# A change to a kernel

A Trainium2 kernel in Tile for eight cores. Each change is traced through the code before it is run; then its result is given, and at the end why.

## The inputs

From the reference program:

~~~python
D_MODEL = 1024
BATCH = 1
SEQ = 128
DEPTH = 1
DEC_BATCH = 1
DEC_SEQ = 512
PAST_LEN = 128
GRID_W = 64
CONV_WIDTH = D_MODEL // 2
DN_HEADS = 4
DN_DK = (D_MODEL // 2) // DN_HEADS
DN_DV = (D_MODEL // 2) // DN_HEADS
DN_KEY = DN_HEADS * DN_DK
DN_VAL = DN_HEADS * DN_DV
CHUNK = 64
D_FF = 2816
N_MOD = 9
EPS = 1e-6
PROJ_DIM = 3 * CONV_WIDTH + 2 * DN_KEY + 2 * DN_VAL + 4 * DN_HEADS
SPLITS = [CONV_WIDTH, 2 * CONV_WIDTH, 3 * CONV_WIDTH,
          3 * CONV_WIDTH + 2 * DN_KEY + DN_VAL,
          3 * CONV_WIDTH + 2 * DN_KEY + 2 * DN_VAL]
kernel_name = "hybrid_conv_gdn_macaron_diffusion_step"
_drawn_inputs = setup_float32
def setup_float32(seed: int = 0) -> dict:
    key = jax.random.key(0)
    ks = jax.random.split(key, 24)
    nrm = lambda k, shape, s: jax.random.normal(k, shape, jnp.float32) * s
    gain = lambda k, shape: 1.0 + 0.02 * jax.random.normal(k, shape, jnp.float32)
    dt = jnp.exp(jax.random.uniform(ks[15], (DEPTH, 2, DN_HEADS), jnp.float32,
                                    np.log(1e-3), np.log(1e-1)))
    return {
        "x_prompt": nrm(ks[0], (BATCH, SEQ, D_MODEL), 1.0),
        "x_sample": nrm(ks[1], (DEC_BATCH, DEC_SEQ, D_MODEL), 1.0),
        "state_dn_fwd": nrm(ks[2], (DEC_BATCH, DEPTH, DN_HEADS, DN_DK, DN_DV), 1.0),
        "state_dn_bwd": nrm(ks[3], (DEC_BATCH, DEPTH, DN_HEADS, DN_DK, DN_DV), 1.0),
        "c": nrm(ks[4], (DEC_BATCH, D_MODEL), 1.0),
        "c_ctx": nrm(ks[5], (D_MODEL,), 1.0),
        "w_ada": nrm(ks[6], (DEPTH, D_MODEL, N_MOD * D_MODEL), 0.5 * D_MODEL ** -0.5),
        "b_ada": nrm(ks[7], (DEPTH, N_MOD * D_MODEL), 0.02),
        "norm_ffn1": gain(ks[8], (DEPTH, D_MODEL)),
        "w_ffn1_in": nrm(ks[9], (DEPTH, D_MODEL, 2 * D_FF), D_MODEL ** -0.5),
        "w_ffn1_out": nrm(ks[10], (DEPTH, D_FF, D_MODEL), D_FF ** -0.5),
        "norm_mix": gain(ks[11], (DEPTH, D_MODEL)),
        "w_mix_in": nrm(ks[12], (DEPTH, D_MODEL, PROJ_DIM), D_MODEL ** -0.5),
        "conv_w": nrm(ks[13], (DEPTH, 3, CONV_WIDTH), 3 ** -0.5),
        "dn_conv_w": nrm(ks[14], (DEPTH, 3, 2 * DN_KEY + DN_VAL), 3 ** -0.5),
        "dn_a_log": jnp.log(jax.random.uniform(ks[16], (DEPTH, 2, DN_HEADS), jnp.float32, 1.0, 16.0)),
        "dn_dt_bias": dt + jnp.log(-jnp.expm1(-dt)),
        "dn_norm": gain(ks[17], (DEPTH, DN_DV)),
        "w_mix_out": nrm(ks[18], (DEPTH, CONV_WIDTH + DN_VAL, D_MODEL), (CONV_WIDTH + DN_VAL) ** -0.5),
        "norm_ffn2": gain(ks[19], (DEPTH, D_MODEL)),
        "w_ffn2_in": nrm(ks[20], (DEPTH, D_MODEL, 2 * D_FF), D_MODEL ** -0.5),
        "w_ffn2_out": nrm(ks[21], (DEPTH, D_FF, D_MODEL), D_FF ** -0.5),
        "norm_final": gain(ks[22], (D_MODEL,)),
    }
def setup_float32(seed=0):
    import zlib
    import numpy as np
    out = dict(_drawn_inputs(seed))
    spreads = {}
    factors = {'state_dn_bwd': 2.887,
     'norm_ffn1': 8.0,
     'dn_norm': 64.0,
     'norm_ffn2': 21.738,
     'norm_final': 7.935}
    for name, (base, spread) in spreads.items():
        noise = np.random.default_rng([zlib.crc32(name.encode()), seed]).standard_normal(out[name].shape)
        drawn = base * np.exp(spread * noise) if base else spread * noise
        out[name] = __import__('jax').numpy.asarray(drawn.astype(out[name].dtype))
    for name, factor in factors.items():
        out[name] = (out[name] * factor).astype(out[name].dtype)
    return out
def setup_inputs():
    return {k: jnp.asarray(v).astype(jnp.bfloat16) for k, v in setup_float32(0).items()}
~~~

## The kernel

This version passes the check below. Parts that the changes do not touch are left out, as marked.

~~~python
import numpy as np
import concourse.bass as bass
from concourse import mybir
from concourse.libnrt import PhysicalAddress, get_dma_mask_from_physical, logical_to_physical_core_id
BF = mybir.dt.bfloat16
F32 = mybir.dt.float32
AF = mybir.ActivationFunctionType
OP = mybir.AluOpType
AX = mybir.AxisListType
ALL8 = ("core_a", "core_b", "hbm")
ds = bass.ds
EPS = 1e-6
def input_shard_spec():
    return {
        "w_ada": (None, ALL8, None),
        "c": (None, ALL8),
        "c_ctx": (ALL8,),
        "w_ffn1_out": (None, ALL8, None),
        "w_ffn2_out": (None, ALL8, None),
        "state_dn_fwd": (None, None, ("core_a", "core_b"), None, None),
        "state_dn_bwd": (None, None, ("core_a", "core_b"), None, None),
    }
def _tables():
# ... lines 24 to 33 left out
    for s in range(7):
        b = 1 << s
        for n in range(64 // b):
            for z in range(2):
                m = (i // (2 * b) == n) & ((i // b) % 2 == 1 - z)
                o = 256 + (2 * s + z) * 64 + n * b
                st[:, o : o + b] = -1.0 * m[:, None]
    own = np.zeros((128, 144), np.float32)
    own[i, 64 + i % 16] = 1.0
    sel = np.zeros((8, 128, 6), np.float32)
    for r in range(8):
# ... lines 45 to 50 left out
        sel[r, :, 5] = -d
    return msk.reshape(2, 128, 256), st, sel, own
def kernel(tc, ins, outs):
    nc = tc.nc
    V, S, P, G = nc.vector, nc.scalar, nc.tensor, nc.gpsimd
# ... lines 56 to 62 left out
    with ExitStack() as st:
# ... lines 64 to 69 left out
        def T(shape, dt, name, tag=None):
            return sb.tile(shape, dt, name=name, tag=tag or name)
        def W(shape, dt, tag):
            return wk.tile(shape, dt, name=tag, tag=tag, bufs=1 if tag[0] in "nc" else 2)
        def iv_ps():
            return mmp.tile([128, 512], F32, name="mmps", tag="mmps")
        def fl_ps():
            return flp.tile([128, 512], F32, name="flps", tag="flps")
        turn = [0]
        def mm_ps():
            turn[0] = (turn[0] + 1) % 6
            return iv_ps() if turn[0] % 3 else fl_ps()
        mm6 = mm_ps
        def tr_ps():
            return trp.tile([128, 1024], BF, name="trps", tag="trps")
        ada1r = T([128, 8, 32], F32, "ada1r")
        lab = T([128, 640], F32, "lab")
        ada2t = T([128, 8, 112], F32, "ada2t")
        a2f = ada2t[:].rearrange("p r f -> p (r f)")
        ada_r = [ada1r[:], a2f[:, 0:384].rearrange("p (r f) -> p r f", r=8), a2f[:, 384:896].rearrange("p (r f) -> p r f", r=8)]
        ADA = ((0, 16), (16, 40), (40, 72))
        abl = T([16, 8, 2, 80], BF, "abl")
        abr = abl[:]
        orecv = lab[:].rearrange("p (r t) -> p r t", r=8)
        land = T([128, 5120], BF, "land")
        PC = ((0, 3), (3, 6), (6, 8))
        f1r = [land[:, 640 * a : 640 * b].rearrange("p (r m t) -> p r m t", r=8, m=b - a) for a, b in PC]
        f2r = land[:].rearrange("p (b f) -> p b f", b=5)
        samp = T([128, 3, 514], BF, "samp")
        prm = T([128, 3, 130], BF, "prm")
        uh = T([128, 10, 4, 66], BF, "uh")
        str_ = T([128, 8, 128], BF, "str")
        hT = T([128, 8, 8, 80], BF, "hT")
        h3a = hT
        fin = [
            (t_[0:80, 0 : 8 * n].rearrange("p (r f) -> p r f", r=8), o_, n)
            for t_, o_, n in (
                (hT[:].rearrange("p a b c -> p (a b c)"), 0, 640),
                (uh[:].rearrange("p a b c -> p (a b c)"), 640, 320),
                (samp[:].rearrange("p a b -> p (a b)"), 960, 64),
            )
        ]
# ... lines 112 to 118 left out
        gsc = T([128, 2], BF, "gsc")
        own = T([128, 144], BF, "own")
        rows = T([80, 128], BF, "rows")
        rows2 = T([46, 128], BF, "rows2")
        S.preload_act_table_set("natural_log_exp_and_others")
        pid = nc.partition_id()
        hreg = nc.s_assert_within(pid >> 1, 0, 3)
        dreg = pid & 1
        S.dma_start(out=cc2[:, 1:2], in_=ins["c"][:, :].rearrange("o p -> p o"))
        S.dma_start(out=cc2[:, 0:1], in_=ins["c_ctx"][:].rearrange("(p o) -> p o", o=1))
        S.dma_start(out=wa[:, 0:1024], in_=ins["w_ada"][0, :, 0:1024])
        S.dma_start(out=wa[:, 1024:2048], in_=ins["w_ada"][0, :, 1024:2048])
        nc.sync.dma_start(out=xo[16:80, :], in_=ins["x_sample"][0, ds(pid * 64, 64), :])
        nc.sync.dma_start(out=xo[0:16, :], in_=ins["x_prompt"][0, ds(pid * 16, 16), :])
        csf = T([128, 2], F32, "csf")
        S.activation(csf[:], cc2[:], AF.Exp, scale=-1.0)
        nc.sync.dma_start(out=idf[:], in_=t_id[:, :])
        nc.sync.dma_start(out=rows[0:72, :], in_=ins["b_ada"][0].rearrange("(r f) -> r f", f=128))
        G.dma_start(out=rows[72:80, :], in_=ins["norm_ffn1"][0].rearrange("(r f) -> r f", f=128))
        G.memset(uh[:, 0:10:9], 0.0)
        cols_at = {"b": 0, "n1": 72}
        def load_rows2():
            r0 = 0
            for nm, src, n in (
                ("n2", ins["norm_mix"][0].rearrange("(r f) -> r f", f=128), 8),
                ("n3", ins["norm_ffn2"][0].rearrange("(r f) -> r f", f=128), 8),
                ("nf", ins["norm_final"][:].rearrange("(r f) -> r f", f=128), 8),
                ("cw", ins["conv_w"][0].rearrange("t (r f) -> (t r) f", f=128), 12),
                ("dn", ins["dn_norm"][:, :], 1),
                ("dc", ins["dn_conv_w"][0].rearrange("t (j h f) -> (t j) h f", j=3, h=4)[:, ds(hreg, 1), :].rearrange(
                    "a h f -> a (h f)"), 9),
            ):
                G.dma_start(out=rows2[r0 : r0 + n, :], in_=src)
                cols_at[nm] = 80 + r0
                r0 += n
        paced = []
        def dep(b_, a_, why="pace"):
            tc.add_manual_dep(
                b_.ins, a_.ins.name,
                mybir.DependencyInfo(mybir.DependencyClass.Sync, mybir.DependencyReason.DATA), reason=why,
            )
        def pdma(out, in_, gate=None):
            b_ = nc.sync.dma_start(out=out, in_=in_)
            if gate is not None:
                dep(b_, gate)
            if len(paced) >= 2:
                dep(b_, paced[-2])
            paced.append(b_)
        def ffn_tiles(nm, tag):
            t_ = T([128, 9216], BF, nm, tag)
            return (t_[:, 0:6144].rearrange("p (k a f) -> p k a f", k=8, a=2),
                    t_[:, 6144:9216].rearrange("p (k f) -> p k f", k=3))
        def load_in(wi, w1, w2, kparts, gates=()):
            kn = 8 // kparts
            for kp in range(kparts):
                for ab in range(2):
                    b_ = nc.sync.dma_start(
                        out=w1[:, kp * kn : kp * kn + kn, ab, 0:352],
                        in_=ins[wi][0, kp * kn * 128 : (kp + 1) * kn * 128, ds(2816 * ab + pid * 352, 352)].rearrange(
                            "(k p) f -> p k f", p=128
                        ),
                    )
                    if gates and gates[2 * kp + ab] is not None:
                        dep(b_, gates[2 * kp + ab])
        def load_out(wo, w2, gate=None):
            pdma(w2[:, 0:2, :], ins[wo][0, 0:256, :].rearrange("(k p) f -> p k f", p=128), gate)
            pdma(w2[0:96, 2, :], ins[wo][0, 256:352, :], gate)
        eps = T([128, 1], F32, "eps")
        V.memset(eps[:], EPS)
        oneb = T([128, 128], BF, "oneb")
        V.memset(oneb[:], 1.0)
        epsq = T([128, 1], F32, "epsq")
        V.memset(epsq[:], 128.0 * EPS)
        onem = T([128, 128], BF, "onem")
        V.memset(onem[:], 1.0 / 1024.0)
        onev = T([128, 128], BF, "onev")
        V.memset(onev[:], 1.0 / 128.0)
        onef = T([128, 128], F32, "onef")
        V.memset(onef[:], 1.0)
        w1, w2 = ffn_tiles("w12", "wf")
        stt = T([128, 128 + 14 * 64], BF, "stt")
        idt = T([128, 128], BF, "idt")
        idn = idt[:]
        bigs = stt[:, 0:128]
        wq = T([128, 8, 3, 128], BF, "wq")
        wz = T([128, 8, 528], BF, "wz")
        wcv = T([128, 8, 1536], BF, "wcv", "wmb")
        wmi = ins["w_mix_in"][0].rearrange("(k p) f -> p k f", p=128)
        def lmask(s, z):
            o_ = 128 + (2 * s + z) * 64
            return stt[:, o_ : o_ + 64]
        def warm(n, cols=512):
            ps = mm_ps()
            for _ in range(n):
                P.matmul(ps[:, 0:cols], lhsT=oneb[:], rhs=wa[:, 0:cols] if cols > 128 else oneb[:, 0:cols],
                         start=True, stop=True)
        def cool(n):
            ps = mm_ps()
            for _ in range(n):
                P.matmul(ps[:, 0:128], lhsT=oneb[:], rhs=onem[:], start=True, stop=True)
        cc = st.enter_context(tc.collective(
            replica_groups=[list(range(8))],
            shared_outs=[t[:] for t in (ada1r, ada2t, abl, lab, land, samp, uh, str_, hT)],
            sems=32,
        ))
        sem_i = [0]
        def xchg(dst, src, acq, **kw):
            s_ = cc.sems[sem_i[0]]
            sem_i[0] += 1
            inc = cc.remote_dma_broadcast_einops(dst, src, remote_sem=s_, **kw)
            cc.wait_inc(s_, inc, acquire=[acq])
        cs = T([128, 2], BF, "cs")
        V.tensor_scalar(csf[:], csf[:], 1.0, None, OP.add)
        V.reciprocal(csf[:], csf[:])
        V.tensor_tensor(cs[:], csf[:], cc2[:], OP.mult)
        ada_s = [T([128, 2 * (b - a)], F32, f"ada{i}s") for i, (a, b) in enumerate(ADA)]
        modT = T([128, 72, 2], F32, "modT")
        colT = T([128, 126], F32, "colT")
        def col(nm, i, n=1):
            return colT[:, cols_at[nm] + i : cols_at[nm] + i + n]
        def ada_pe(ph, ps):
            j0, j1 = ADA[ph]
            for j in range(j0, j1):
                P.matmul(ps[:, 2 * (j - j0) : 2 * (j - j0) + 2], lhsT=wa[:, 128 * j : 128 * j + 128], rhs=cs[:],
                         start=True, stop=True)
        def ada_send(ph, ps):
            cp = V.tensor_copy(ada_s[ph][:], ps)
            xchg(ada_r[ph], ada_s[ph][:], ada_r[ph], repeat="R p f -> S p R f")
            return cp
        def ada_mm(ph):
            ps = mm_ps()
            ada_pe(ph, ps)
            return ada_send(ph, ps[:, 0 : 2 * (ADA[ph][1] - ADA[ph][0])])
        def ada_sum(ph):
            j0, j1 = ADA[ph]
            dst = ada_r[ph]
            V.tensor_reduce(
                out=modT[:, j0:j1, :].rearrange("p a b -> p (a b)"),
                in_=dst.rearrange("p r f -> p f r"), axis=AX.X, op=OP.add,
            )
            V.tensor_tensor(
                modT[:, j0:j1, :], modT[:, j0:j1, :],
                col("b", j0, j1 - j0).unsqueeze(2).to_broadcast([128, j1 - j0, 2]), OP.add,
            )
        ada_cp = ada_mm(0)
        V.tensor_copy(idt[:], idf[:])
        load_rows2()
        def expand(nm, src, eng):
            t_ = T([128, 8, 80], BF, nm)
            eng.tensor_copy(t_[:, :, 0:16], src[:, :, 0:1].to_broadcast([128, 8, 16]))
            eng.tensor_copy(t_[:, :, 16:80], src[:, :, 1:2].to_broadcast([128, 8, 64]))
            return t_
        def gain(nm, m, nw):
            t_ = T([128, 8, 2], F32, nm)
            V.tensor_tensor(t_[:], modT[:, 8 * m : 8 * m + 8, :], col(nw, 0, 8).unsqueeze(2).to_broadcast([128, 8, 2]), OP.mult)
            return t_
        ss = T([80, 2], F32, "ss")
        xn = T([80, 1024], BF, "xn", "t2")
# ... lines 277 to 297 left out
        for q in range(4):
            sl = slice(2 * q, 2 * q + 2)
            tpv = xps[q // 2][:, 160 * (q % 2) : 160 * (q % 2) + 160].rearrange("p (k t) -> p k t", k=2)
            cols_ = ((1, 16, 80), (0, 0, 16))
            for c_, a, b in cols_:
                V.tensor_tensor(h1[:, sl, a:b], tpv[:, :, a:b], gn1[:, sl, c_ : c_ + 1].to_broadcast([128, 2, b - a]), OP.mult)
            for c_, a, b in cols_:
                last_h1 = V.tensor_tensor(h1[:, sl, a:b], h1[:, sl, a:b],
                                          modT[:, sl, c_ : c_ + 1].to_broadcast([128, 2, b - a]), OP.add)
            h1_at.append(last_h1)
            xchg(hT[:, :, sl, :], h1[:, sl], hT[:, :, sl, :], repeat="R p k t -> S p R k t")
        V.memset(w1[:, :, :, 352:384], 0.0)
        V.memset(w2[96:128, 2, :], 0.0)
        load_in("w_ffn1_in", w1, w2, 2, (None, ada_cp, ada_cp, last_h1))
        warm(3)
        xoT = T([128, 8, 80], F32, "xoT")
        for o_, i_ in (
            (selt[:], t_sel[ds(pid, 1), :, :].rearrange("a p f -> (a p) f")),
            (mskt[:], t_msk[ds(dreg, 1), :, :].rearrange("a p (m f) -> (a p) m f", m=2)),
            (gsc[:, 0:1], ins["dn_a_log"][0].rearrange("d h -> (d h)")[ds(dreg * 4 + hreg, 1)].partition_broadcast(128)),
            (gsc[:, 1:2], ins["dn_dt_bias"][0].rearrange("d h -> (d h)")[ds(dreg * 4 + hreg, 1)].partition_broadcast(128)),
            (own[:], t_own[:, :]),
            (s0[:, 0], ins["state_dn_fwd"][0, 0, 0]),
            (s0[:, 1], ins["state_dn_bwd"][0, 0, 0]),
        ):
            G.dma_start(out=o_, in_=i_)
        for q in range(4):
            pdma(wa[:, 2048 + 1792 * q : 3840 + 1792 * q], ins["w_ada"][0, :, 2048 + 1792 * q : 3840 + 1792 * q], last_h1)
        load_out("w_ffn1_out", w2)
        def load_mix(gate):
            for j in (1, 0, 2):
                pdma(wq[:, :, j, :], wmi[:, :, ds(1536 + 512 * j + hreg * 128, 128)], gate)
            for k in range(2):
                pdma(wz[:, 4 * k : 4 * k + 4], wmi[:, 4 * k : 4 * k + 4, 3072:3600])
            pdma(stt[:], t_st[:, :])
        v1, v2 = ffn_tiles("v12", "v12")
        V.memset(v1[:, :, :, 352:384], 0.0)
        V.memset(v2[96:128, 2, :], 0.0)
        for t_, n in ((samp, 513), (prm, 129)):
            G.memset(t_[:, :, 0:1], 0.0)
            G.memset(t_[:, :, n : n + 1], 0.0)
        cw = T([128, 3, 4, 80], BF, "cwx")
        D = T([128, 640], BF, "D")
        DT = T([128, 640], BF, "DT")
        r3 = lambda ap: ap.rearrange("p (c f) -> p c f", f=128)
        for dst in (D, DT):
            G.tensor_copy(r3(dst[:]), idn.unsqueeze(1).to_broadcast([128, 5, 128]))
        dg = T([128, 9, 128], BF, "dg")
        def cols2():
            tp = tr_ps()
            P.transpose(tp[:, 0:46], rows2[:], idt[0:46, 0:46])
            V.tensor_copy(colT[:, 80:126], tp[:, 0:46])
            V.tensor_scalar(colT[:, 32:40], colT[:, 32:40], 1.0, None, OP.add)
            V.tensor_scalar(colT[:, 56:64], colT[:, 56:64], 1.0, None, OP.add)
            for t in range(3):
                G.tensor_copy(cw[:, t], col("cw", 4 * t, 4).unsqueeze(2).to_broadcast([128, 4, 80]))
            for i in range(9):
                G.tensor_scalar(dg[:, i], idn, col("dc", i), None, OP.mult)
        def ffn_up(hsl, w1, gv, mids={}, mid=None):
            for i in range(3):
                ps = [[mm_ps() for _ in range(2)] for _ in range(2)]
                for kt in range(8):
                    for ab in range(2):
                        for hf in range(2):
                            P.matmul(ps[ab][hf][:, 0:320], lhsT=w1[:, kt, ab, 128 * i : 128 * i + 128],
                                     rhs=hsl(kt, hf),
                                     start=(kt == 0), stop=(kt == 7))
                if i == 2 and mid:
                    mid()
                for hf in range(2):
                    sl = W([128, 320], F32, "sl")
                    S.activation(sl[:], ps[0][hf][:, 0:320], AF.Silu)
                    gv(i, hf, sl[:], ps[1][hf][:, 0:320])
                if i in mids:
                    mids[i]()
            S.preload_act_table_set("natural_log_exp_and_others")
        def ffn1_down(g, w2, gt):
            for q, (m0_, m1_) in enumerate(PC):
                snd = T([128, 8, m1_ - m0_, 80], BF, f"f1s{q}", f"fs{q}")
                for mt in range(m0_, m1_):
                    for hf in range(2):
                        ps = mm_ps()
                        for i in range(3):
                            P.matmul(ps[:, 0:320], lhsT=w2[:, i, 128 * mt : 128 * mt + 128], rhs=g[:, i, hf],
                                     start=(i == 0), stop=(i == 2))
                        src = ps[:, 0:320].rearrange("p (s t) -> p s t", s=4)
                        for c_, a, b in ((1, 16, 80), (0, 0, 16)):
                            o_, i_, g_ = snd[:, 4 * hf : 4 * hf + 4, mt - m0_, a:b], src[:, :, a:b], gt[:, mt, c_ : c_ + 1]
                            if hf == 0:
                                last_s = S.activation(o_, i_, AF.Identity, scale=g_)
                            else:
                                V.tensor_scalar(o_, i_, g_, None, OP.mult)
                xchg(f1r[q], snd[:], f1r[q], rearrange="R p S m t -> S p R m t")
            return last_s
        BK = ((0, 2), (2, 4), (4, 5))
        def ffn2_down(g, w2, grow):
            for q, (b0, b1) in enumerate(BK):
                snd = T([128, b1 - b0, 1024], BF, f"f2s{q}", f"fs{q}")
                for b in range(b0, b1):
                    for h in range(2):
                        ps = mm_ps()
                        cs_ = slice(512 * h, 512 * h + 512)
                        for i in range(3):
                            P.matmul(ps[:], lhsT=g[:, i, b].rearrange("p s t -> p (s t)"),
                                     rhs=w2[:, i, cs_], start=(i == 0), stop=(i == 2))
                        V.tensor_tensor(snd[:, b - b0, cs_], ps[:], grow[:, min(b, 1), cs_], OP.mult)
                xchg(f2r[:, b0:b1], snd[:], f2r[:, b0:b1], rearrange="R (S t) b f -> S (R t) b f", sizes={"t": 16})
        mx = {}
        def wcv_load(q, gate=None):
            for k in range(2):
                pdma(wcv[:, 4 * k : 4 * k + 4, 512 * q : 512 * q + 512],
                     wmi[:, 4 * k : 4 * k + 4, 512 * q : 512 * q + 512], gate)
        def mods_a():
            load_mix(ada_mm(1))
        def half_gate(nm, o_):
            mx[nm] = T([128, 8, 2], F32, nm)
            V.tensor_scalar(mx[nm][:], modT[:, o_ : o_ + 8, :], 0.5, None, OP.mult)
        def mods_c():
            ada_sum(2)
            half_gate("gh3", 64)
            mx["gn3"] = gain("gn3", 7, "n3")
            for nm, src in (("g2x", modT[:, 40:48, :]), ("n3x", mx["gn3"][:]), ("s3x", modT[:, 48:56, :])):
                mx[nm] = expand(nm, src, G)
        def mods_b():
            ada_sum(1)
            half_gate("gh1", 16)
            mx["gn2"] = gain("gn2", 4, "n2")
            for nm, src in (("n2x", mx["gn2"][:]), ("s2x", modT[:, 24:32, :])):
                mx[nm] = expand(nm, src, G)
        hsl = lambda kt, hf: hT[:, 4 * hf : 4 * hf + 4, kt, :]
        g1_ = T([128, 3, 2, 320], BF, "g1_", "fg")
        ffn_up(hsl, w1, lambda i, hf, a, b: V.tensor_tensor(g1_[:, i, hf], a, b, OP.mult), {0: cols2, 1: mods_a}, mods_b)
        f1_end = ffn1_down(g1_, w2, mx["gh1"])
        n2x, s2x = mx["n2x"], mx["s2x"]
        wo = T([128, 8, 1024], BF, "wo", "wf")
        woi = ins["w_mix_out"][0].rearrange("(k p) f -> p k f", p=128)
        def rstd(pn):
            rs = W([128, 80], F32, "nrs")
            S.activation(rs[:], pn[:, 0:80], AF.Ln, bias=eps[:])
            S.activation(rs[:], rs[:], AF.Exp, scale=-0.5)
            return rs
        def update_norm(pieces, fill, xsrc, nx, sx, hout, outp, send, idle, after=None, busy=None):
            pn, pc = mm_ps(), mm_ps()
            sq = W([128, 8, 80], BF, "nsq")
            xg = W([128, 8, 80], F32, "nxg")
            def keep(n):
                for _ in range(n):
                    P.matmul(pc[:, 0:128], lhsT=oneb[:], rhs=onem[:], start=True, stop=True)
            def pn_mm(q):
                for k in range(*pieces[q]):
                    P.matmul(pn[:, 0:80], lhsT=onem[:], rhs=sq[:, k], start=(k == 0), stop=(k == 7))
            for q, (a, b) in enumerate(pieces):
                keep(idle[q])
                sl = slice(a, b)
                fill(q)
                if q:
                    pn_mm(q - 1)
                xv = xsrc(q)
                S.activation(sq[:, sl], xv, AF.Square)
                (G if xsrc is mix_v and q == 0 else V).tensor_tensor(xg[:, sl], xv, nx[:, sl], OP.mult)
                if after:
                    after(q)
            pn_mm(len(pieces) - 1)
            rs = rstd(pn)
            if busy:
                busy(pc[:, 128:192])
            keep(idle[-1])
            for a, b in outp:
                sl = slice(a, b)
                rb = rs[:].unsqueeze(1).to_broadcast([128, b - a, 80])
                V.tensor_tensor(xg[:, sl], xg[:, sl], rb, OP.mult)
                V.tensor_tensor(hout[:, sl], xg[:, sl], sx[:, sl], OP.add)
                send(sl)
            return keep
        def res_x(ps, q):
            a, b = PC[q]
            for kt in range(a, b):
                P.matmul(ps[:, 80 * (kt - a) : 80 * (kt - a) + 80], lhsT=xo[:, 128 * kt : 128 * kt + 128],
                         rhs=idt[0:80, 0:80], start=(kt == a), stop=True, skip_group_check=True)
        mix_v = lambda q: xoT[:, 4 * q : 4 * q + 4]
        px = [mm_ps() for _ in PC]
        for q in range(3):
            res_x(px[q], q)
        def fill1(q):
            n = 80 * (PC[q][1] - PC[q][0])
            for r in range(8):
                P.matmul(px[q][:, 0:n], lhsT=idn, rhs=f1r[q][:, r], start=False, stop=True, skip_group_check=True)
        xs = lambda q: px[q][:, 0 : 80 * (PC[q][1] - PC[q][0])].rearrange("p (a b) -> p a b", b=80)
        h2 = T([128, 8, 80], BF, "h2", "hh")
        def send_h2(sl):
            xchg(hT[:, :, sl, :], h2[:, sl], hT[:, :, sl, :], repeat="R p k t -> S p R k t")
            if sl.stop == 8:
                ps = mm_ps()
                for k in range(8):
                    P.matmul(ps[0:16, 0:80], lhsT=wz[:, k, 512:528], rhs=h2[:, k], start=(k == 0), stop=(k == 7))
                V.tensor_copy(abs_[:, 0], ps[0:16, 0:80])
                gate_ab.append(V.tensor_tensor(abs_[:, 1], ps[0:16, 0:80], abs_[:, 0], OP.subtract))
                xchg(abr, abs_[:], abr, repeat="R p a t -> S p R a t")
                ada_send(2, ada_ps[0])
# ... lines 497 to 499 left out
        def ada_busy(ps):
            ada_pe(2, ps)
            ada_ps.append(ps)
        AGP = ((0, 1), (1, 2), (2, 4), (4, 6), (6, 8))
# ... lines 504 to 509 left out
        for k in range(4):
            pdma(wo[:, 2 * k : 2 * k + 2], woi[:, 2 * k : 2 * k + 2], gate_ab[0])
        def proj4(wt, c0, ps, bs=range(4)):
            for b in bs:
                for k in range(8):
                    P.matmul(ps[:, b * 80 : b * 80 + 80], lhsT=wt[:, k, c0 + 128 * b : c0 + 128 * b + 128],
                             rhs=h2[:, k], start=(k == 0), stop=(k == 7))
            return ps[:, 0:320].rearrange("p (b t) -> p b t", b=4)
        def proj_head(j, pj, ks):
            for k in ks:
                for hf in range(2):
                    P.matmul(pj[hf][:, 0:320], lhsT=wq[:, k, j, :], rhs=hsl(k, hf), start=(k == 0), stop=(k == 7))
        def head_copy(j, pj):
            for hf in range(2):
                pv = pj[hf][:, 0:320].rearrange("p (r t) -> p r t", r=4)
                (S.copy if hf else V.tensor_copy)(
                    samp[:, j, 1 + 256 * hf : 257 + 256 * hf].rearrange("p (r t) -> p r t", r=4), pv[:, :, 16:80])
                (S.copy if hf else V.tensor_copy)(
                    prm[:, j, 1 + 64 * hf : 65 + 64 * hf].rearrange("p (r t) -> p r t", r=4), pv[:, :, 0:16])
        CH = [slice(128 * c, 128 * c + 128) for c in range(5)]
        IG = [(0, 2), (2, 5)]
        GR = [(0, 4), (4, 5)]
# ... lines 532 to 536 left out
        A_, qkT, qg, AT = gq[:, 5], gq[:, 6], gq[:, 7], gq[:, 8]
        def conv_s(j, ps):
            for t in range(3):
                P.matmul(ps[:, 0:512], lhsT=dg[:, 3 * t + j], rhs=samp[:, j, t : t + 512], start=(t == 0), stop=(t == 2))
            S.activation(qkv[:, j, 0:512], ps[:, 0:512], AF.Silu)
        def conv_p(js, ps):
            n = len(js)
            for i, j in enumerate(js):
                for t in range(3):
                    P.matmul(ps[:, 128 * i : 128 * i + 128], lhsT=dg[:, 3 * t + j], rhs=prm[:, j, t : t + 128],
                             start=(t == 0), stop=(t == 2))
            jj = slice(js[0], js[-1] + 1, max(1, js[-1] - js[0]))
            S.activation(qkv[:, jj, 512:640], ps[:, 0 : 128 * n].rearrange("p (j t) -> p j t", j=n), AF.Silu)
# ... lines 550 to 617 left out
        LK = T([128, 5], F32, "LK")
# ... lines 619 to 627 left out
        F_ = gd[:, 2]
        rqb = T([128, 640], F32, "rqb", "wq")[:]
        oss = gd[:, 1, 0:512].rearrange("p (s t) -> p s t", s=8)
        osp = gd[:, 1, 512:640].rearrange("p (s t) -> p s t", s=8)
        def half(t_, a, b, s, z):
            bb = 1 << s
            return t_[:, 128 * a : 128 * b].rearrange("p (n t b) -> p n t b", t=2, b=bb)[:, :, z, :]
# ... lines 635 to 649 left out
        pw = {}
        def f_pj(nm, c0, b):
            if b == 0:
                pw[nm] = fl_ps()
            proj4(wcv, c0, pw[nm], (b,))
        def f_pcopy(nm, dst):
            S.copy(dst, pw[nm][:, 0:320].rearrange("p (b t) -> p b t", b=4))
        def lev0(gi, dst, src, z, eng):
            a, b = IG[gi]
            nch = b - a
            tmp = W([128, nch, 64], BF, f"l0{a}{z}")
            eng.tensor_tensor(tmp[:], half(src, a, b, 0, z).rearrange("p (c n) b -> p c (n b)", c=nch),
                              lmask(0, z).unsqueeze(1).to_broadcast([128, nch, 64]), OP.mult)
            eng.tensor_tensor(half(dst, a, b, 0, z), half(dst, a, b, 0, z),
                              tmp[:].rearrange("p c (n b) -> p (c n) b", b=1), OP.add)
        def a_t(gi):
            a, b = IG[gi]
            tps = tr_ps()
            for c in range(a, b):
                P.transpose(tps[:, 128 * (c - a) : 128 * (c - a) + 128], A_[:, CH[c]], idn)
            S.copy(AT[:, 128 * a : 128 * b], tps[:, 0 : 128 * (b - a)])
# ... lines 671 to 696 left out
        def f_tok(j, dst, a, b):
            tps = tr_ps()
            for c in range(a, b):
                P.transpose(tps[:, 128 * (c - a) : 128 * (c - a) + 128], qkv[:, j, CH[c]], idn)
            S.copy(dst[:, 128 * a : 128 * b], tps[:, 0 : 128 * (b - a)])
        def f_cs2():
            conv_s(2, fl_ps())
        def f_cp():
            conv_p((0, 2), fl_ps())
            S.preload_act_table_set("natural_log_exp_and_others")
            S.activation(ex[:, 0:4], exi[:], AF.Exp)
        def f_scales():
            V.tensor_scalar(cxs[:, 0:2], ex[:, 0:2], w0, None, OP.mult)
            V.tensor_scalar(cxs[:, 2:4], ex[:, 0:2], w1_, None, OP.mult)
        def f_pool(*ks):
            bc = lambda t_, i: t_[:, i].unsqueeze(2).to_broadcast([128, 5, 128])
            ops = ((kb0, ktok, cxs, 0), (kb1, ktok, cxs, 2), (vb0, vtok, cxs, 1), (vb1, vtok, cxs, 3), (kg, ktok, ex, 2))
            for dst, src, t_, i in (ops[k] for k in ks):
                G.tensor_tensor(r3(dst[:, 0:640]), r3(src[:, 0:640]), bc(t_, i), OP.mult)
        def f_gcb(gi):
            a, b = GR[gi]
            pw["g"] = fl_ps()
            for c in range(a, b):
                for h in range(2):
                    P.matmul(pw["g"][:, 128 * (c - a) : 128 * (c - a) + 128], lhsT=gth[:, h, c : c + 1].to_broadcast([128, 128]),
                             rhs=mincb[:], start=(h == 0), stop=(h == 1))
        def f_gcv(gi):
            a, b = GR[gi]
            n = 128 * (b - a)
            ps = pw["g"]
            S.activation(eg[:, 128 * a : 128 * b], ps[:, 0:n], AF.Exp)
            V.tensor_tensor(r3(gcbN[:, 128 * a : 128 * b]), r3(ps[:, 0:n]),
                            mskt[:, 1:2, :].to_broadcast([128, b - a, 128]), OP.add)
        def f_sq():
            G.tensor_tensor(sqk[:, 0], qkv[:, 0], qkv[:, 0], OP.mult)
            G.tensor_tensor(qg, qkv[:, 0], eg[:], OP.mult)
        def f_u0():
            V.tensor_tensor(u0[:], cct, pw["ch"][:, 0:320].rearrange("p (b t) -> p b t", b=4), OP.mult)
            V.tensor_copy(ue[:, :, 0:64], u0[:, :, 16:80])
            gate_ab.append(V.tensor_copy(ue[:, :, 64:66], u0[:, :, 0:16:15]))
            xchg(uh[:, 1:9], ue[:], uh[:], repeat="R p b e -> S p R b e")
        def f_u1():
            ul = uh[:, ds(pid, 1)].rearrange("p o b e -> p (o b) e")
            ur = uh[:, ds(pid + 2, 1)].rearrange("p o b e -> p (o b) e")
            V.tensor_copy(un[0][:, :, 16:80], ul[:, :, 0:64])
            V.tensor_copy(un[1][:, :, 16:80], ur[:, :, 0:64])
            V.tensor_copy(un[0][:, :, 0:1], ul[:, :, 65:66])
            V.tensor_copy(un[1][:, :, 15:16], ur[:, :, 64:65])
        def f_u2():
            V.tensor_copy(un[0][:, :, 1:16], u0[:, :, 0:15])
            V.tensor_copy(un[1][:, :, 0:15], u0[:, :, 1:16])
            for i in range(2):
                V.tensor_tensor(un[i][:], un[i][:], cw[:, 2 * i], OP.mult)
        def f_u34():
            G.tensor_tensor(u0[:], u0[:], cw[:, 1], OP.mult)
            G.tensor_tensor(u0[:], u0[:], un[0][:], OP.add)
            G.tensor_tensor(u0[:], u0[:], un[1][:], OP.add)
            G.tensor_tensor(ycat[:, 0:4], u0[:], cbt, OP.mult)
        def f_E2(cs_):
            for c in cs_:
                S.activation(E2[:, CH[c]], gcbN[:, CH[c]], AF.Exp, bias=ngc[:, c : c + 1])
        def f_qk(a, b):
            ps = fl_ps()
            for c in range(a, b):
                P.matmul(ps[:, 128 * (c - a) : 128 * (c - a) + 128], lhsT=qkv[:, 1, CH[c]], rhs=qkv[:, 0, CH[c]],
                         start=True, stop=True)
            V.tensor_tensor(qkT[:, 128 * a : 128 * b], ps[:, 0 : 128 * (b - a)], E2[:, 128 * a : 128 * b], OP.mult)
        def f_rq(a, b):
            ps = trp.tile([128, 512], F32, name="trps", tag="trps")
            P.matmul(ps[:, 0 : 128 * (b - a)], lhsT=oneb[:], rhs=sqk[:, 0, 128 * a : 128 * b], start=True, stop=True)
            S.activation(rqb[:, 128 * a : 128 * b], ps[:, 0 : 128 * (b - a)], AF.Ln, bias=epsq[:], scale=128.0)
        sc = W([128, 128], F32, "stf")
        sbf = T([128, 128], BF, "st_b0")
        def f_s0():
            V.tensor_scalar(sc[:], s0[:, 0], selt[:, 2:3], None, OP.mult)
            V.scalar_tensor_tensor(sc[:], s0[:, 1], selt[:, 3:4], sc[:], OP.mult, OP.add)
            V.tensor_copy(sbf[:], sc[:])
        def f_zs():
            V.tensor_scalar(zs, zs, col("dn", 0), None, OP.mult)
        grow = T([128, 2, 1024], BF, "grow")
        gd_ = {}
        def f_dgh(z):
            if not z:
                gd_[0] = T([128, 2, 8, 128], BF, "dgh", "wmb")
            G.tensor_tensor(gd_[0][:, z], idn.unsqueeze(1).to_broadcast([128, 8, 128]),
                            mx["gh3"][:, :, z : z + 1].to_broadcast([128, 8, 128]), OP.mult)
        pj = lambda nm, c0: [lambda b=b: f_pj(nm, c0, b) for b in range(4)]
        no = lambda: None
        L = lambda f, *a: lambda: f(*a)
# ... lines 786 to 798 left out
        for s in range(1, 7):
            bb = 1 << s
            yz = {}
            for a, b in IG3:
                nch = b - a
                ps = iv_ps()
                for z, lt, rt in ((0, AT, D), (1, A_, DT)):
                    for c in range(a, b):
                        o_ = 64 * (nch * z + c - a)
                        P.matmul(ps[:, o_ : o_ + 64].rearrange("p (n b) -> p n b", b=bb),
                                 lhsT=lt[:, CH[c]], rhs=half(rt, c, c + 1, s, z), start=True, stop=True)
                y = W([128, 2, nch, 64], BF, f"yz{a}")
# ... lines 811 to 816 left out
            for a, b in IG3:
# ... lines 818 to 826 left out
                for z, rt in ((0, D), (1, DT)):
                    (V.tensor_copy if s == 1 else S.copy)(half(rt, a, b, s, z),
                           ps[:, 64 * nch * z : 64 * nch * (z + 1)].rearrange("p (n b) -> p n b", b=bb))
                if fills:
                    fills.pop(0)()
        def apply_t(out_, kind, a, b):
            for c in range(a, b):
                o_ = out_[:, 128 * (c - a) : 128 * (c - a) + 128]
                if kind == "w":
                    P.matmul(o_, lhsT=kb0[:, CH[c]], rhs=DT[:, CH[c]], start=True, stop=False)
                    P.matmul(o_, lhsT=kb1[:, CH[c]], rhs=D[:, CH[c]], start=False, stop=True)
                else:
                    P.matmul(o_, lhsT=DT[:, CH[c]], rhs=vb0[:, CH[c]], start=True, stop=False)
                    P.matmul(o_, lhsT=D[:, CH[c]], rhs=vb1[:, CH[c]], start=False, stop=True)
        for f in fills:
            f()
# ... lines 843 to 848 left out
        vp = T([128, 128], BF, "vp")
        S.copy(vp[:], psu[:, 0:128])
        S.activation(rqb, rqb, AF.Exp, scale=-0.5)
        pm = [fl_ps(), fl_ps()]
        mm_ps = iv_ps
        def mix_mm(k0, qs):
            for q in qs:
                for k in range(k0, k0 + 4):
                    for m in range(4):
                        mt = 4 * q + m
                        P.matmul(pm[q][:, 80 * m : 80 * m + 80], lhsT=wo[:, k, 128 * mt : 128 * mt + 128], rhs=ycat[:, k],
                                 start=(k == 0 and m == 0), stop=(k == 7), skip_group_check=True)
        load_in("w_ffn2_in", v1, v2, 2, (gate_ab[1],) * 4)
        load_out("w_ffn2_out", v2, gate_ab[1])
        nfr = T([128, 512], BF, "nfr", "t2b")
        for h in range(2):
            nc.sync.dma_start(out=nfr[64 * h : 64 * h + 64, :],
                              in_=ins["norm_final"][512 * h : 512 * h + 512].partition_broadcast(64))
        sfin = T([128, 128], BF, "sfin")
        def prompt_out():
            ps = mm_ps()
            P.matmul(ps[:, 0:128], lhsT=vp[:], rhs=qkT[:, CH[4]], start=True, stop=True)
            V.tensor_tensor(osp.rearrange("p a b -> p (a b)"), ps[:, 0:128], rqb[:, CH[4]], OP.mult)
            xchg(orecv[:, :, 0:16], osp, orecv, rearrange="R p S t -> S p R t")
            ps = mm_ps()
            P.matmul(ps[:, 0:128], lhsT=kg[:, CH[4]], rhs=vp[:], start=True, stop=True)
            S.copy(sfin[:], ps[:, 0:128])
            xchg(str_[:], sfin[:], str_[:], repeat="R p f -> S p R f")
        for i in range(4):
            cr = dreg * (3 - 2 * i) + i
# ... lines 879 to 901 left out
        for d in range(2):
            nc.sync.dma_start(out=outs[2 + d][0, 0].rearrange("h k v -> k h v"), in_=str_[:, d::2, :])
        for z in range(2):
            for h in range(2):
                ps = mm_ps()
                P.matmul(ps[:], lhsT=oneb[:], rhs=gd_[0][:, z, 4 * h : 4 * h + 4].rearrange("p a b -> p (a b)"),
                         start=True, stop=True)
                S.copy(grow[:, z, 512 * h : 512 * h + 512], ps[:])
        mix_mm(0, (0,))
        orv = orecv.rearrange("p (h d) t -> p d h t", d=2)
# ... lines 912 to 914 left out
        for hs in hh_:
            V.tensor_tensor(o[:, hs], orv[:, 0, hs], orv[:, 1, hs], OP.add)
            S.activation(osq[:, hs], o[:, hs], AF.Square)
        ps = mm_ps()
        for q, hs in enumerate(hh_):
            V.tensor_tensor(o[:, hs], o[:, hs], zs[:, hs], OP.mult)
            P.matmul(ps[:, 160 * q : 160 * q + 160], lhsT=onev[:], rhs=osq[:, hs], start=True, stop=True)
        mix_mm(0, (1,))
        orq = ors[:].rearrange("p a b -> p (a b)")
        S.activation(orq, ps[:, 0:320], AF.Ln, bias=eps[:])
        S.activation(orq, orq, AF.Exp, scale=-0.5)
        for q, hs in enumerate(hh_):
            V.tensor_tensor(ycat[:, 4 + 2 * q : 6 + 2 * q, :], o[:, hs], ors[:, hs], OP.mult)
        for ks, q in (((4, 5), 0), ((6, 7), 0), ((4, 5), 1), ((6, 7), 1)):
            for k in ks:
                for m in range(4):
                    mt = 4 * q + m
                    P.matmul(pm[q][:, 80 * m : 80 * m + 80], lhsT=wo[:, k, 128 * mt : 128 * mt + 128], rhs=ycat[:, k],
                             start=False, stop=(k == 7), skip_group_check=True)
        h3 = T([128, 8, 80], BF, "h3", "hh")
        def mix_x(q):
            sl = slice(4 * q, 4 * q + 4)
            tmp = W([128, 4, 80], F32, "rtmp")
            V.tensor_tensor(tmp[:], pm[q][:, 0:320].rearrange("p (a b) -> p a b", a=4), g2x[:, sl, :], OP.mult)
            V.tensor_tensor(xoT[:, sl, :], tmp[:], xoT[:, sl, :], OP.add)
        def after_x(q):
            sl = slice(4 * q, 4 * q + 4)
            S.copy(xhl[:, 0, sl], xoT[:, sl])
            G.tensor_tensor(xhl[:, 1, sl], xoT[:, sl], xhl[:, 0, sl], OP.subtract)
        xhl = T([128, 2, 8, 80], BF, "xhl", "wz")
        keep = update_norm(((0, 4), (4, 8)), mix_x, mix_v, n3x, s3x, h3, AGP,
                           lambda sl: xchg(hT[:, :, sl, :], h3[:, sl], hT[:, :, sl, :], repeat="R p k t -> S p R k t"),
                           (0, 0, 0), after_x)
        px = [trp.tile([128, 512], F32, name="trps", tag="trps") for _ in range(2)]
        ROWS = (0, 16)
        for g_ in range(2):
            for part in range(2):
                for kt in range(8):
                    hp = 64 * (kt // 4)
                    P.matmul(px[g_][hp : hp + 64, 128 * (kt % 4) : 128 * (kt % 4) + 128],
                             lhsT=xhl[:, part, kt, ROWS[g_] : ROWS[g_] + 64], rhs=idn,
                             start=(part == 0 and kt % 4 == 0), stop=True, skip_group_check=True)
        mm_ps = mm6
        blk = idf
        V.tensor_tensor(blk[:, 0:64], idf[:, 0:64], idf[:, 64:128], OP.add)
        V.tensor_scalar(blk[:, 0:64], blk[:, 0:64], 1.0 / 1024.0, None, OP.mult)
        V.tensor_copy(blk[:, 64:128], blk[:, 0:64])
        S.preload_act_table_set("silu_and_others")
        g2_ = T([128, 3, 5, 8, 16], BF, "g2_", "fg")
        bv = lambda ap: ap.rearrange("p (s b t) -> p s b t", s=4, b=5)
        ffn_up(hsl, v1, lambda i, hf, a, b: V.tensor_tensor(
            g2_[:, i, :, 4 * hf : 4 * hf + 4, :].rearrange("p b s t -> p s b t"), bv(a), bv(b), OP.mult))
        ffn2_down(g2_, v2, grow)
        ytok = T([128, 3, 512], BF, "ytok", "wf")
        fs_, rs = T([128, 3], F32, "fs_"), T([128, 3], F32, "frs")
        junk = T([128, 512], BF, "junk", "fg")
        tn = T([128, 3, 512], F32, "tn", "wq")
        HH = (slice(0, 512), slice(512, 1024))
        uhf = uh[:].rearrange("p a b c -> p (a b c)")
        hTf = hT[:].rearrange("p a b c -> p (a b c)")
        def add_blocks(g_, b0, b1):
            for b in range(b0, b1):
                for h in range(2):
                    o_ = 64 - (16 * b - ROWS[g_])
                    P.matmul(px[g_][64 * h : 64 * h + 64, :], lhsT=own[:, o_ : o_ + 64], rhs=f2r[:, b, HH[h]],
                             start=False, stop=True, skip_group_check=True)
        def norm_rows(g_, n_):
            S.activation(junk[:], px[g_][:], AF.Square, accum_out=fs_[:, n_ : n_ + 1])
            V.tensor_tensor(tn[:, n_], px[g_][:], nfr[:], OP.mult)
            ps = mm_ps()
            P.matmul(ps[:, 0:1], lhsT=blk[:], rhs=fs_[:, n_ : n_ + 1], start=True, stop=True)
            r_ = rs[:, n_ : n_ + 1]
            S.activation(r_, ps[:, 0:1], AF.Ln, bias=eps[:])
            S.activation(r_, r_, AF.Exp, scale=-0.5)
            V.tensor_scalar(ytok[:, n_], tn[:, n_], r_, None, OP.mult)
        def home(arm):
            rank = arm.logical % 8
            at = [logical_to_physical_core_id(arm.logical - rank + r, arm.node_id_4) for r in range(8)]
            masks = [get_dma_mask_from_physical(p_, at[0]) for p_ in at]
            to = PhysicalAddress.from_phys(at[0], node_id=arm.node_id_4)
            return rank, dict(pid=to.pnc, routing_id=to.rid, dma_engine_mask=masks[rank]), sum(m.bit_count() for m in masks)
        def send_rows(batches, last=False):
            for b_ in batches:
                due.append((cc.sems[sem_i[0]], *b_))
                sem_i[0] += 1
            for arm in tc.SwitchCoreId([mybir.EngineType.Pool], n=128):
                rank, to, inc = home(arm)
                for sem, moves, _ in due[len(due) - len(batches) :]:
                    for slot, src in moves:
                        cc.remote_dma(slot(rank), src, remote_sem=sem, **to)
                if rank == 0 and last:
                    for sem, moves, whole in due:
                        cc.wait_inc(sem, inc * len(moves), acquire=whole)
        def rows_to(n_, h, p0, p1, at):
            q0 = 64 * h + p0
            return (lambda r: hTf[q0 : q0 + p1 - p0, 512 * r : 512 * r + 512],
                    ytok[64 * h + at : 64 * h + at + p1 - p0, n_])
        due = []
        slots = lambda h, p0, p1: hTf[64 * h + p0 : 64 * h + p1, 0:4096]
        add_blocks(0, 0, 2)
        norm_rows(0, 0)
        send_rows([([rows_to(0, h, 0, 32, 0)], [slots(h, 0, 32)]) for h in range(2)])
        cool(4)
        add_blocks(1, 2, 4)
        norm_rows(1, 1)
        send_rows([([rows_to(1, h, 32, 64, 16) for h in range(2)], [slots(h, 32, 64) for h in range(2)])])
        add_blocks(1, 4, 5)
        norm_rows(1, 2)
        send_rows([([(lambda r, c=c: uhf[32 * c : 32 * c + 16, 256 * r : 256 * r + 256],
                      ytok[64 * (c // 2) + 48 : 64 * (c // 2) + 64, 2, 256 * (c % 2) : 256 * (c % 2) + 256])
                     for c in range(4)], [uhf[:, 0:2048]])], last=True)
        o0 = outs[0][0].rearrange("(r p) f -> p r f", r=8)
        o1 = outs[1][0].rearrange("(r p) f -> p r f", r=8)
        lv = [hTf[64 * h : 64 * h + 64, 0:4096].rearrange("p (r f) -> p r f", r=8) for h in range(2)]
        for h in range(2):
            nc.sync.dma_start(out=o1[0:16, :, HH[h]], in_=lv[h][16:32])
            nc.sync.dma_start(out=o0[:, :, HH[h]], in_=lv[h][0:16])
        for h in range(2):
            (nc.sync, S)[h].dma_start(out=o1[16:48, :, HH[h]], in_=lv[h][32:64])
        for c in range(4):
            (nc.sync, S)[c % 2].dma_start(out=o1[48:64, :, 256 * c : 256 * c + 256],
                        in_=uhf[32 * c : 32 * c + 16, 0:2048].rearrange("p (r f) -> p r f", r=8))
~~~

## The check

Each version is built for the chip and then run in the instruction-level simulator with its race detector on. The run must end, and the outputs must be finite and agree with the reference within bounds. A version can fail by a data race, a semaphore race, a deadlock, NaN or inf, wrong values, a read of memory that it has not written, or a refusal by the build. The simulator fills memory that was never written with NaN and refuses most reads of bytes that still belong to an earlier tile. Tile gives a tile its slot at its first write; tiles of one tag take their slots in the order in which the code first writes them, while other ready work may be reordered; a deadlock over slots is found when the kernel is built.

## Change 1, to the kernel above

~~~diff
--- before.py
+++ after.py
@@ -164,8 +164,7 @@
             if len(paced) >= 2:
                 dep(b_, paced[-2])
             paced.append(b_)
-        def ffn_tiles(nm, tag):
-            t_ = T([128, 9216], BF, nm, tag)
+        def ffn_tiles(t_):
             return (t_[:, 0:6144].rearrange("p (k a f) -> p k a f", k=8, a=2),
                     t_[:, 6144:9216].rearrange("p (k f) -> p k f", k=3))
         def load_in(wi, w1, w2, kparts, gates=()):
@@ -195,7 +194,7 @@
         V.memset(onev[:], 1.0 / 128.0)
         onef = T([128, 128], F32, "onef")
         V.memset(onef[:], 1.0)
-        w1, w2 = ffn_tiles("w12", "wf")
+        w1, w2 = ffn_tiles(T([128, 9216], BF, "w12", "wf"))
         stt = T([128, 128 + 14 * 64], BF, "stt")
         idt = T([128, 128], BF, "idt")
         idn = idt[:]
@@ -216,9 +215,10 @@
             ps = mm_ps()
             for _ in range(n):
                 P.matmul(ps[:, 0:128], lhsT=oneb[:], rhs=onem[:], start=True, stop=True)
+        v12 = T([128, 9216], BF, "v12")
         cc = st.enter_context(tc.collective(
             replica_groups=[list(range(8))],
-            shared_outs=[t[:] for t in (ada1r, ada2t, abl, lab, land, samp, uh, str_, hT)],
+            shared_outs=[t[:] for t in (ada1r, ada2t, abl, lab, land, samp, uh, str_, hT, v12)],
             sems=32,
         ))
         sem_i = [0]
@@ -330,7 +330,7 @@
             for k in range(2):
                 pdma(wz[:, 4 * k : 4 * k + 4], wmi[:, 4 * k : 4 * k + 4, 3072:3600])
             pdma(stt[:], t_st[:, :])
-        v1, v2 = ffn_tiles("v12", "v12")
+        v1, v2 = ffn_tiles(v12)
         V.memset(v1[:, :, :, 352:384], 0.0)
         V.memset(v2[96:128, 2, :], 0.0)
         for t_, n in ((samp, 513), (prm, 129)):
@@ -939,14 +939,17 @@
             V.tensor_tensor(xoT[:, sl, :], tmp[:], xoT[:, sl, :], OP.add)
         def after_x(q):
             sl = slice(4 * q, 4 * q + 4)
-            S.copy(xhl[:, 0, sl], xoT[:, sl])
-            G.tensor_tensor(xhl[:, 1, sl], xoT[:, sl], xhl[:, 0, sl], OP.subtract)
+            for a, b, o_ in ((32, 80, 0), (0, 32, 48)):
+                e = o_ + b - a
+                S.copy(xhl[:, 0, sl, o_:e], xoT[:, sl, a:b])
+                G.tensor_tensor(xhl[:, 1, sl, o_:e], xoT[:, sl, a:b], xhl[:, 0, sl, o_:e], OP.subtract)
         xhl = T([128, 2, 8, 80], BF, "xhl", "wz")
         keep = update_norm(((0, 4), (4, 8)), mix_x, mix_v, n3x, s3x, h3, AGP,
                            lambda sl: xchg(hT[:, :, sl, :], h3[:, sl], hT[:, :, sl, :], repeat="R p k t -> S p R k t"),
                            (0, 0, 0), after_x)
         px = [trp.tile([128, 512], F32, name="trps", tag="trps") for _ in range(2)]
-        ROWS = (0, 16)
+        ROWS = (16, 0)
+        AT = {0: (0, 32), 1: (0, 48), 4: (0, 16), 2: (1, 0), 3: (1, 16)}
         for g_ in range(2):
             for part in range(2):
                 for kt in range(8):
@@ -970,13 +973,13 @@
         junk = T([128, 512], BF, "junk", "fg")
         tn = T([128, 3, 512], F32, "tn", "wq")
         HH = (slice(0, 512), slice(512, 1024))
-        uhf = uh[:].rearrange("p a b c -> p (a b c)")
         hTf = hT[:].rearrange("p a b c -> p (a b c)")
-        def add_blocks(g_, b0, b1):
-            for b in range(b0, b1):
+        every = v12[0:80, 0:8192].rearrange("p (r f) -> p r f", r=8)
+        def add_blocks(*bs):
+            for b in bs:
+                g_, at = AT[b]
                 for h in range(2):
-                    o_ = 64 - (16 * b - ROWS[g_])
-                    P.matmul(px[g_][64 * h : 64 * h + 64, :], lhsT=own[:, o_ : o_ + 64], rhs=f2r[:, b, HH[h]],
+                    P.matmul(px[g_][64 * h : 64 * h + 64, :], lhsT=own[:, 64 - at : 128 - at], rhs=f2r[:, b, HH[h]],
                              start=False, stop=True, skip_group_check=True)
         def norm_rows(g_, n_):
             S.activation(junk[:], px[g_][:], AF.Square, accum_out=fs_[:, n_ : n_ + 1])
@@ -1005,32 +1008,30 @@
                 if rank == 0 and last:
                     for sem, moves, whole in due:
                         cc.wait_inc(sem, inc * len(moves), acquire=whole)
-        def rows_to(n_, h, p0, p1, at):
-            q0 = 64 * h + p0
-            return (lambda r: hTf[q0 : q0 + p1 - p0, 512 * r : 512 * r + 512],
-                    ytok[64 * h + at : 64 * h + at + p1 - p0, n_])
+        def rows_to(n_, at, p0, p1, h):
+            src = ytok[64 * h + at : 64 * h + at + p1 - p0, n_]
+            if p0 == 64:
+                return lambda r: every[p0:p1, r, HH[h]], src
+            return lambda r: hTf[64 * h + p0 : 64 * h + p1, 512 * r : 512 * r + 512], src
+        def slots(h, p0, p1):
+            return hTf[64 * h + p0 : 64 * h + p1, 0:4096].rearrange("p (r f) -> p r f", r=8)
         due = []
-        slots = lambda h, p0, p1: hTf[64 * h + p0 : 64 * h + p1, 0:4096]
-        add_blocks(0, 0, 2)
+        add_blocks(0, 1)
         norm_rows(0, 0)
-        send_rows([([rows_to(0, h, 0, 32, 0)], [slots(h, 0, 32)]) for h in range(2)])
+        send_rows([([rows_to(0, 32, 0, 32, h) for h in range(2)], [slots(h, 0, 32) for h in range(2)])])
         cool(4)
-        add_blocks(1, 2, 4)
+        add_blocks(2, 3)
         norm_rows(1, 1)
-        send_rows([([rows_to(1, h, 32, 64, 16) for h in range(2)], [slots(h, 32, 64) for h in range(2)])])
-        add_blocks(1, 4, 5)
-        norm_rows(1, 2)
-        send_rows([([(lambda r, c=c: uhf[32 * c : 32 * c + 16, 256 * r : 256 * r + 256],
-                      ytok[64 * (c // 2) + 48 : 64 * (c // 2) + 64, 2, 256 * (c % 2) : 256 * (c % 2) + 256])
-                     for c in range(4)], [uhf[:, 0:2048]])], last=True)
+        send_rows([([rows_to(1, 0, 32, 64, h)], [slots(h, 32, 64)]) for h in range(2)])
+        add_blocks(4)
+        norm_rows(0, 2)
+        send_rows([([rows_to(2, 16, 64, 80, h) for h in range(2)], [every[64:80]])], last=True)
         o0 = outs[0][0].rearrange("(r p) f -> p r f", r=8)
         o1 = outs[1][0].rearrange("(r p) f -> p r f", r=8)
-        lv = [hTf[64 * h : 64 * h + 64, 0:4096].rearrange("p (r f) -> p r f", r=8) for h in range(2)]
-        for h in range(2):
-            nc.sync.dma_start(out=o1[0:16, :, HH[h]], in_=lv[h][16:32])
-            nc.sync.dma_start(out=o0[:, :, HH[h]], in_=lv[h][0:16])
-        for h in range(2):
-            (nc.sync, S)[h].dma_start(out=o1[16:48, :, HH[h]], in_=lv[h][32:64])
-        for c in range(4):
-            (nc.sync, S)[c % 2].dma_start(out=o1[48:64, :, 256 * c : 256 * c + 256],
-                        in_=uhf[32 * c : 32 * c + 16, 0:2048].rearrange("p (r f) -> p r f", r=8))
+        with tc.If(pid == 0):
+            for h in range(2):
+                nc.sync.dma_start(out=o1[0:16, :, HH[h]], in_=slots(h, 16, 32))
+                nc.sync.dma_start(out=o0[:, :, HH[h]], in_=slots(h, 0, 16))
+            for h in range(2):
+                nc.sync.dma_start(out=o1[16:48, :, HH[h]], in_=slots(h, 32, 64))
+            nc.sync.dma_start(out=o1[48:64], in_=every[64:80])
~~~

### Trace

1. The hunks in the diff's order:
 - `ffn_tiles(t_)` takes a tile instead of making one.
 - `w1, w2` come from `T([128, 9216], BF, "w12", "wf")`, with the same name and tag.
 - `v12` is created before the collective and added to `shared_outs`.
 - `v1, v2 = ffn_tiles(v12)`.
 - `after_x` writes `xhl` in two column pieces.
 - `ROWS = (16, 0)` and a new dict `AT`.
 - `uhf` is dropped. `every` is a view of `v12[0:80, 0:8192]`. `add_blocks(*bs)` uses `AT`.
 - `rows_to` and `slots` are rewritten. There are still three `send_rows` calls, with batches 1, 2, 1.
 - The output DMAs go under `tc.If(pid == 0)`, all on the sync queue.

2. Tile creation. `T(shape, dt, "v12")` falls back to tag `"v12"`, the tag it had before, so space does not grow. The first local writes are still `V.memset(v1[:, :, :, 352:384], 0.0)` and `V.memset(v2[96:128, 2, :], 0.0)`. Tiles such as `uh` and `samp` also sit in `shared_outs` and get a local memset later. No other printed tile carries tag `"v12"`.

3. `after_x`. Piece (32, 80, 0) has e = 48, so `xhl` columns 0..47 hold tokens 32..79. Piece (0, 32, 48) has e = 80, so columns 48..79 hold tokens 0..31. All 80 columns are written for both parts and both q. The Pool subtract reads `xoT` and `xhl`, which are SBUF, so it is legal there. `xhl` has tag `"wz"`, as before.

4. Does the transposed base agree with `AT`?
 - Group 0 takes `xhl` columns 16..79: rows 0..31 are tokens 48..79 and rows 32..63 are tokens 0..31.
 - Group 1 takes columns 0..63: rows 0..47 are tokens 32..79 and rows 48..63 are tokens 0..15.
 - Block b holds tokens 16b..16b+15. Block 0 at (0, 32) is token 0; block 1 at (0, 48) is token 16; block 4 at (0, 16) is token 64; block 2 at (1, 0) is token 32; block 3 at (1, 16) is token 48. All five agree.

5. `own[:, 64 - at : 128 - at]`. Since `own[i, 64 + i % 16] = 1`, column j of the slice is one where j = at + i % 16. At at = 48 the slice is 16..80; at at = 0 it is 64..128. Both lie inside 144 columns, and each block's sixteen rows sum over the eight ranks' partitions.

6. Does the name `AT` damage an earlier use? `A_, qkT, qg, AT = gq[:, 5], ...` binds it as the transposed matrix. `a_t` and the level loop, `for z, lt, rt in ((0, AT, D), (1, A_, DT))`, read it. That loop runs while the program is traced, before the rebinding, and `for f in fills: f()` drains the deferred closures before it too. The new dict comes after `update_norm`, and afterwards only `add_blocks` reads the name. The reuse does no harm.

7. PSUM. `px[0]` is read by `norm_rows(0, 0)`, then gets block 4, then is read again by `norm_rows(0, 2)`. The accumulating matmuls use `start=False`. The Trainium skill's PSUM page says that such a matmul adds where the written bit is set and that engine reads do not alter it. The base matmuls set the bits on every column and quadrant: kt = 0 clears partitions 0..63, kt = 4 clears 64..127, and neither clears the other's. Tile orders the read before the next write. Rows 32..63 do not change with block 4, because `own` gives them zeros. Rows 0..31 lack FFN terms in the first pass, but they are finite and are not sent.

8. Sends.
 - First: `ytok[64h+32 : 64h+64, 0]` goes to `hTf[64h : 64h+32, 512r : 512r+512]`: tokens 0..31.
 - Second: `ytok[64h : 64h+32, 1]` goes to `hTf[64h+32 : 64h+64, ...]`: tokens 32..63.
 - Third: `ytok[64h+16 : 64h+32, 2]` goes to `every[64:80, r, HH[h]]`: tokens 64..79, shape [16, 512] on both sides.
 - For r = 0 the columns of `every` are 0..1023, for r = 3 they are 3072..4095, for r = 7 they are 7168..8191. With two halves every byte of `every[64:80]` is written.

9. Semaphores. Batches of 1, 2 and 1 take four entries, as 2, 1 and 1 did. `due[len(due) - len(batches):]` picks entry 0, then 1..2, then 3. Rank 0 waits `inc * len(moves)`: 2·inc, inc, inc and 2·inc. Each is the full number of increments all eight ranks send on it, so no partial count can satisfy a wait. The acquire lists cover both `slots` halves and `every[64:80]`.

10. Can a remote write reach rank 0's `v12` while it still holds FFN weights in use? A sender's third send needs `ytok[:, 2]`, which needs `add_blocks(4)`, which reads `f2r[:, 4]` after the wait on the exchange from all ranks. Rank 0's share is `f2s2`, made by a Vector multiply of the PSUM result of its last `v2` matmuls. The Trainium skill says that matmuls complete in program order. `g2_` depends on all the `v1` matmuls, and the earlier `f2r` blocks were awaited before the second send on the same Pool stream. The weight loads fed those matmuls. So every local use of partitions 64..79 precedes the remote write along a chain of waits.

11. The `hT` slots: the first send needs `f2r` blocks 0 and 1 from rank 0. Each covers all s, hence both hf of `g2_`, hence every `hsl` read in rank 0's second `ffn_up`. The output slots follow the last read of `hT`.

12. Outputs. `slots(h, 0, 16)` to `o0`, `slots(h, 16, 32)` to `o1[0:16]`, `slots(h, 32, 64)` to `o1[16:48]`, `every[64:80]` to `o1[48:64]`: shapes [16, 8, 512] twice, [32, 8, 512] and [16, 8, 1024]. These are tokens 0..15 as prompt and 16..79 as sample. Partitions come from dim 0 alone in each SBUF view.

13. `tc.If(pid == 0)`. `pid` is a runtime value used on several engines already, and the branch holds only sync DMAs. Other ranks now skip these stores. Before, they stored their own `hT` contents without receiving any rows, so a correct result could only have come from rank 0. Whether the builder takes an equality on `pid` is not visible; a comparison is the form the block expects.

14. Weighing: no fault was found in rows, counts, slots or ordering. The riskiest new access is the remote write into `every[64:80]` over FFN weights; it is closed by the dependence of `add_blocks(4)` on rank 0's last `f2r` exchange. The remaining doubt is the conditional block. The forecast is a pass.

Verdict before the run: it passes the check (chance of passing: 77 in 100).

### Result

The version passed the check.

## Why change 1 passed

A near version failed with a data race:

~~~text
concourse.bass_interp.WorkerRaceCondition: Worker process crashed during simulation: 1 (exit code 1)
Worker 1 raised bass_rust.RaceCondition: Multi-core race on v12_177: prior op issued by core 0, current op issued by core 7 (detected on core 0)
WRITE(v12_177) without proper synchronization with prior op READ(v12_177) which is core 0 PE instruction #1955, but this WRITE is only synchronized with core 0 PE instructions through #1927.
[cut]
~~~

From that version to this one:

~~~diff
--- before.py
+++ after.py
@@ -974,4 +974,5 @@
         tn = T([128, 3, 512], F32, "tn", "wq")
         HH = (slice(0, 512), slice(512, 1024))
+        hTf = hT[:].rearrange("p a b c -> p (a b c)")
         every = v12[0:80, 0:8192].rearrange("p (r f) -> p r f", r=8)
         def add_blocks(*bs):
@@ -1009,13 +1010,18 @@
                         cc.wait_inc(sem, inc * len(moves), acquire=whole)
         def rows_to(n_, at, p0, p1, h):
-            return (lambda r: every[p0:p1, r, HH[h]], ytok[64 * h + at : 64 * h + at + p1 - p0, n_])
+            src = ytok[64 * h + at : 64 * h + at + p1 - p0, n_]
+            if p0 == 64:
+                return lambda r: every[p0:p1, r, HH[h]], src
+            return lambda r: hTf[64 * h + p0 : 64 * h + p1, 512 * r : 512 * r + 512], src
+        def slots(h, p0, p1):
+            return hTf[64 * h + p0 : 64 * h + p1, 0:4096].rearrange("p (r f) -> p r f", r=8)
         due = []
         add_blocks(0, 1)
         norm_rows(0, 0)
-        send_rows([([rows_to(0, 32, 0, 32, h) for h in range(2)], [every[0:32]])])
+        send_rows([([rows_to(0, 32, 0, 32, h) for h in range(2)], [slots(h, 0, 32) for h in range(2)])])
         cool(4)
         add_blocks(2, 3)
         norm_rows(1, 1)
-        send_rows([([rows_to(1, 0, 32, 64, h)], [every[32:64, :, HH[h]]]) for h in range(2)])
+        send_rows([([rows_to(1, 0, 32, 64, h)], [slots(h, 32, 64)]) for h in range(2)])
         add_blocks(4)
         norm_rows(0, 2)
@@ -1024,7 +1030,8 @@
         o1 = outs[1][0].rearrange("(r p) f -> p r f", r=8)
         with tc.If(pid == 0):
-            nc.sync.dma_start(out=o1[0:16], in_=every[16:32])
-            nc.sync.dma_start(out=o0, in_=every[0:16])
             for h in range(2):
-                nc.sync.dma_start(out=o1[16:48, :, HH[h]], in_=every[32:64, :, HH[h]])
+                nc.sync.dma_start(out=o1[0:16, :, HH[h]], in_=slots(h, 16, 32))
+                nc.sync.dma_start(out=o0[:, :, HH[h]], in_=slots(h, 0, 16))
+            for h in range(2):
+                nc.sync.dma_start(out=o1[16:48, :, HH[h]], in_=slots(h, 32, 64))
             nc.sync.dma_start(out=o1[48:64], in_=every[64:80])
~~~

The place where it could most easily have broken is a peer's row write landing in rank 0's `v12` while its matmuls still read `v2`, columns 6144..9215. `every` covers columns 0..8191, so cores 6 and 7 write into `v2`: core 7 into 7168..8191, the weights for i = 1.

In the near version the first send also went to `every[0:32]`. It follows `add_blocks(0, 1)`, so it is ordered only behind rank 0's exchange of blocks 0 and 1. `ffn2_down` still has blocks 2, 3 and 4 to multiply by `w2[:, i, cs_]`. The message matches: a write issued by core 7, a read by core 0's PE #1955, ordering only through #1927. The message does not name the lines. Of core 0's PE instructions only the i = 1 matmuls of `ffn2_down` read core 7's columns, and the third send also goes to `every` in the version that passed. So the writer is the first send or the second one, which also went to `every` and was ordered behind blocks 2 and 3 with block 4 still to multiply.

Here `if p0 == 64:` sends only the last rows to `every`. They depend on `add_blocks(4)`, hence on rank 0's `f2s2`, made after its last `v2` matmul. The earlier rows go to `hTf`, whose last local reads, through `hsl`, precede `g2_`.

The rule comes from the code and the message: a remote write must follow the receiver's last read of those bytes. The Trainium skill adds that matmuls complete in program order. No chip run is shown (not run).

The trace in hindsight. The forecast was right. Step 10 decided it, with step 11 for the slots in `hT`: only the write into `every[64:80]` needs rank 0's whole `ffn2_down` behind it, and it has that through block 4. Recounted, the 2·inc, inc, inc and 2·inc of step 9, the row map of step 4 and the `own` slices of step 5 all hold.

Step 2 is wrong in one detail: `uh` does not get its memset later, because `G.memset(uh[:, 0:10:9], 0.0)` stands before the collective is created. Of the two tiles it names, only `samp` is listed first and memset afterwards.

Step 13 left open whether the builder takes `pid == 0`; the pass settles that it builds and simulates. Step 6 and the tag claim of step 2 rest on printed lines only, with parts left out. The trace named no second fault. It did not ask what an earlier send into `every` would meet, which is the near version's failure.

To carry over. When peers push results into a buffer that held weights, check for each send separately that its inputs depend on the receiver's last matmul reading those bytes; a send fed by an early block proves nothing about later blocks.
